# A change to a kernel

A Trainium2 kernel in raw Bass. Each change is traced through the code before it is run; then its result is given, and at the end why.

## The inputs

From the reference program:

~~~python
D_MODEL = 1024
BATCH = 1
SEQ = 256
DEPTH = 2
N_META = 16
BLOCK = 128
N_PAD = BLOCK - N_META
FOX_HEADS = 8
FOX_HEAD_DIM = D_MODEL // 16
FOX_WIDTH = FOX_HEADS * FOX_HEAD_DIM
GLA_HEADS = 4
GLA_WIDTH = D_MODEL // 2
GLA_DV = GLA_WIDTH // GLA_HEADS
GLA_DK = GLA_DV // 2
GLA_KWIDTH = GLA_HEADS * GLA_DK
GLA_GATE_RANK = 16
GLA_GATE_TEMP = 16.0
D_FF = ((8 * D_MODEL // 3 + 127) // 128) * 128
RMS_EPS = 1e-6
SPLIT_SIZES = (FOX_WIDTH, FOX_WIDTH, FOX_WIDTH, FOX_HEADS, GLA_KWIDTH, GLA_KWIDTH, GLA_WIDTH, GLA_GATE_RANK, GLA_WIDTH, D_MODEL, D_MODEL)
N_IN = 3 * FOX_WIDTH + FOX_HEADS + 2 * GLA_KWIDTH + 2 * GLA_WIDTH + GLA_GATE_RANK + 2 * D_MODEL
N_A_LAYERS = DEPTH // 2
N_B_LAYERS = DEPTH - N_A_LAYERS
MEM_TOKENS = 256
D_FF_2 = 2816
HEAD_DIM = 64
MEM_HEADS = 4
MEM_WIDTH = MEM_HEADS * HEAD_DIM
MLSTM_HEADS = 4
MLSTM_HEAD_DIM = 192
MLSTM_WIDTH = MLSTM_HEADS * MLSTM_HEAD_DIM
MLSTM_CHUNK = 128
CONV_WIDTH = 4
HEADS_PER_GROUP = 4
NUM_BUCKETS = 32
def setup_inputs(seed=0):
    out = dict(first_inputs(seed))
    for name, value in second_inputs(seed + 1).items():
        if name != "x":
            out[name + "_2"] = value
    return out
def setup_inputs(seed=0):
    import zlib
    import numpy as np
    out = dict(_drawn_inputs(seed))
    spreads = {}
    factors = {'g_gla_out': 2.799,
     'g_pre_ffn2': 3.656,
     'g_post_ffn2': 5.236,
     'ffn1_norm_2': 8.0,
     'ffn2_norm_2': 8.0,
     'mix_norm_2': 7.617,
     'mem_norm_2': 8.0,
     'mem_q_norm_2': 8.0,
     'mem_k_norm_2': 8.0,
     'a_h_norm_2': 41.966,
     'b_q_norm_2': 42.457,
     'kv_norm_2': 33.094,
     'kv_k_norm_2': 37.492,
     'rel_bias_2': 50.829}
    for name, (base, spread) in spreads.items():
        noise = np.random.default_rng([zlib.crc32(name.encode()), seed]).standard_normal(out[name].shape)
        drawn = base * np.exp(spread * noise) if base else spread * noise
        out[name] = __import__('jax').numpy.asarray(drawn.astype(out[name].dtype))
    for name, factor in factors.items():
        out[name] = (out[name] * factor).astype(out[name].dtype)
    return out
~~~

## The kernel

This version passes the check below. Parts that the changes do not touch are left out, as marked.

~~~python
import math
from contextlib import ExitStack
import numpy as np
import concourse.bass as bass
from concourse import mybir
F32 = mybir.dt.float32
F32R = mybir.dt.float32r
ALU = mybir.AluOpType
ACT = mybir.ActivationFunctionType
AX_X = mybir.AxisListType.X
P = 128
D = 1024
KD = D // P
SEQ = 256
N_META = 16
T1 = N_META + SEQ
DEPTH = 2
D_FF = 2816
NF = D_FF // P
EPS = 1e-6
NEG = -1e30
RING = 4
SLOT = 1024
LEAD = 3
TURNS = NF // 2
assert NF % 2 == 0 and RING == 4
UNITS_PER_LAYER = 192
UNITS = DEPTH * UNITS_PER_LAYER + 4 * 3 * NF + 49 + 12 + 20
assert UNITS_PER_LAYER % RING == 0
FOX_HEADS, HD = 8, 64
FOX_W = FOX_HEADS * HD
GLA_HEADS, GLA_DK, GLA_DV = 4, 64, 128
GLA_KW, GLA_W, GATE_RANK = GLA_HEADS * GLA_DK, GLA_HEADS * GLA_DV, 16
SUB = 16
N_SUB = T1 // SUB
SPLIT = (FOX_W, FOX_W, FOX_W, FOX_HEADS, GLA_KW, GLA_KW, GLA_W, GATE_RANK, GLA_W, D, D)
SPLIT_AT = [sum(SPLIT[:i]) for i in range(len(SPLIT))]
ML_HEADS, ML_DK = 4, 192
ML_W = ML_HEADS * ML_DK
MH = ML_DK // 2
MEM_W = 256
DIL_GROUPS = ((128, 1), (512, 4), (2048, 16))
DIL_HEADS = 4
DIL_W = 3 * DIL_HEADS * HD
BUCKETS, MAX_DIST = 32, 2048
TOK_TILES1 = [(0, 128), (128, 128), (256, 16)]
TOK_TILES2 = [(0, 128), (128, 128)]
CONST_W = [("ident", 128), ("mean1024", 128), ("mean128", 128), ("mean64", 128), ("mean192", 128), ("ones", T1),
           ("causal", 384), ("causalT", 256), ("pickd", 2 * 80), ("rep", GLA_HEADS * 128), ("blocks", 4 * 128),
           ("sel", 4 * 128)]
CONST_AT = {}
# ... lines 52 to 55 left out
CONST_N = _at
# ... lines 57 to 96 left out
    def __init__(self, name, eng, sem, spare):
        self.name, self.eng, self.sem = name, eng, sem
        self.n = 0
        self.open = False
        self.spare = spare
        self.loop = 0
        self.seen = {}
    def at(self, n):
        return (self.sem, self.loop, n)
    def now(self):
        return self.at(self.n)
    def wait(self, *toks):
        for tok in toks:
            if tok is None:
                continue
            sem, loop, n = tok
            if isinstance(loop, int) and loop + n <= 0:
                continue
            key = sem.name
            if self.seen.get(key, -10 ** 9) >= n:
                continue
            self.seen[key] = n
            self.eng.wait_ge(sem, loop + n)
            self.open = not isinstance(loop, int)
    def settle(self):
        if self.open:
            self.eng.sem_inc(self.spare, 1)
            self.open = False
    def tick(self, ins):
        ins.then_inc(self.sem, 1)
        self.n += 1
        return self.now()
class Ring:
    def __init__(self, nc, raw, hi, lo, full, hi_ready, lo_ready, used, spare):
        self.nc, self.raw, self.hi, self.lo = nc, raw, hi, lo
        self.full, self.hi_ready, self.lo_ready, self.used, self.spare = full, hi_ready, lo_ready, used, spare
        self.loads = self.splits = self.freed = 0
        self.loop = self.loop_slot = self.loop16 = 0
        self.hold = False
    def split(self, AC, VE, PO):
        n, slot = self.splits, self.splits % RING
        AC.wait((self.full[slot], self.loop16, 16 * (n // RING + 1)), (self.used, self.loop, n + 1))
        self.nc.scalar.activation(self.hi[:, slot, :], self.raw[:, slot, :], ACT.Copy).then_inc(self.hi_ready, 1)
        lane = PO if slot == RING - 1 else VE
        lane.wait((self.hi_ready, self.loop, n + 1))
        if lane is PO:
            lane.settle()
        lane.eng.tensor_tensor(self.lo[:, slot, :], self.raw[:, slot, :], self.hi[:, slot, :].bitcast(F32),
                               ALU.subtract).then_inc(self.lo_ready[slot], 1)
        self.splits += 1
    def catch_up(self, AC, VE, PO, count=None):
        while self.splits < min(self.loads + LEAD, self.limit) and count != 0:
            self.split(AC, VE, PO)
            count = None if count is None else count - 1
    def take(self, src, AC, VE, PO, rows=P):
        n, slot = self.loads, self.loads % RING
        a, b = src.shape[1], src.shape[2]
        def view(t):
            return t[0:rows, slot, 0:a * b].rearrange("p (a b) -> p a b", a=a)
        self.nc.sync.wait_ge(self.lo_ready[slot], self.loop_slot + n // RING + 1)
        if not isinstance(self.loop, int):
            self.nc.sync.sem_inc(self.spare, 1)
        self.nc.sync.dma_start(view(self.raw), src).then_inc(self.full[slot], 16)
        self.loads += 1
        if not self.hold:
            self.catch_up(AC, VE, PO)
        return dict(w=(view(self.hi), view(self.lo)), hi=(self.hi_ready, self.loop, n + 1),
                    lo=(self.lo_ready[slot], self.loop_slot, n // RING + 2))
    def release(self, ins):
        ins.then_inc(self.used, 1)
        self.freed += 1
        return (self.used, self.loop, RING + self.freed)
def program(nc, IN, out):
    ctx = ExitStack()
    with ctx:
        def sb(name, shape, dt=F32):
            return ctx.enter_context(nc.sbuf_tensor(name, shape, dt))
        def sem(name):
            return ctx.enter_context(nc.semaphore(name))
        bank = [ctx.enter_context(nc.psum_tensor(f"bank{i}", [P, 512], F32)) for i in range(8)]
# ... lines 177 to 189 left out
        gain2 = sb("gain2", [P, 80])
        gain3 = sb("gain3", [MH, 72])
        gcur = sb("gcur", [P, 56])
        small = sb("small", [P, 64])
        wau = sb("wau", [GATE_RANK, GLA_KW])
        def C(name):
            a, w = CONST_AT[name]
            return cst[:, a:a + w]
# ... lines 198 to 206 left out
        PE = Lane("pe", nc.tensor, sem("pe_done"), spare)
        AC = Lane("act", nc.scalar, sem("act_done"), spare)
        VE = Lane("dve", nc.vector, sem("dve_done"), spare)
        PO = Lane("pool", nc.gpsimd, sem("pool_done"), spare)
# ... lines 211 to 217 left out
        def ve(fn, toks, *a, **k):
            VE.wait(*toks)
            return VE.tick(getop(nc.vector, fn)(*a, **k))
        def po(fn, toks, *a, **k):
            PO.wait(*toks)
            PO.settle()
            return PO.tick(getop(nc.gpsimd, fn)(*a, **k))
        def getop(eng, fn):
            return {"tt": eng.tensor_tensor, "ts": eng.tensor_scalar, "copy": eng.tensor_copy, "memset": eng.memset,
                    "stt": nc.vector.scalar_tensor_tensor, "ttr": nc.vector.tensor_tensor_reduce,
                    "scan": nc.vector.tensor_tensor_scan, "rmax": nc.vector.reduce_max,
                    "recip": nc.vector.reciprocal}[fn]
        act_set = [None]
        def ac(toks, out_, in_, func, **k):
            if func in (ACT.Exp, ACT.Ln) and act_set[0] != "exp_ln":
                nc.scalar.preload_act_table_set("natural_log_exp_and_others")
                act_set[0] = "exp_ln"
            elif func in (ACT.Silu, ACT.Sigmoid):
                act_set[0] = func
            AC.wait(*toks)
            return AC.tick(nc.scalar.activation(out_, in_, func, **k))
        def mm(out_, lhsT, rhs, start, stop):
            return nc.tensor.matmul(out_, lhsT, rhs, start=start, stop=stop, skip_group_check=True)
        def rsqrt(dst, src, toks):
            t = ac(toks, dst, src, ACT.Ln, bias=eps[0:src.shape[0], :])
            t = ac([t], dst, dst, ACT.Exp, scale=-0.5)
            u = ry[0:src.shape[0], 0:src.shape[1]]
            t = ve("stt", [t, VE.now()], u, src, EPS, dst, ALU.add, ALU.mult)
            t = ve("stt", [t], u, u, -0.5, dst, ALU.mult, ALU.mult)
            return ve("stt", [t], dst, u, 1.5, dst, ALU.add, ALU.mult)
        def par_load(dst, src, toks=(), slow=False):
            PO.wait(*toks)
            PO.settle()
            if slow:
                with nc.allow_non_contiguous_dma(reason="a few small columns"):
                    nc.gpsimd.dma_start(dst, src).then_inc(par, 16)
            else:
                nc.gpsimd.dma_start(dst, src).then_inc(par, 16)
            par_n[0] += 16
        def par_all():
            return (par, par_n[1], par_n[0])
        def forget():
            for ln in lanes:
                ln.seen = {}
        def join(but=None):
            toks = [ln.now() for ln in lanes]
            for ln in lanes:
                if ln is not but:
                    ln.wait(*[t for t in toks if t[0] is not ln.sem])
        scopes = [0]
        class Scope:
            def __init__(self):
                self.stack = ExitStack()
                scopes[0] += 1
                self.id = scopes[0]
                self.count = 0
            def take(self, *shape, dt=F32):
                self.count += 1
                t = self.stack.enter_context(nc.sbuf_tensor(f"s{self.id}_{self.count}", [P] + list(shape), dt))
                return t[tuple([slice(None)] * (1 + len(shape)))]
            def pair(self, *shape):
                return self.take(*shape, dt=F32R), self.take(*shape, dt=F32R)
            def close(self):
                self.stack.close()
# ... lines 282 to 308 left out
        ident = C("ident")
        taken = [None] * 8
        def turn_rows(src, rows, t, dst, c0):
            for k in range(KD):
                b = 4 + k % 4
                PE.wait(taken[b])
                tk = PE.tick(nc.tensor.transpose(bank[b][:, 0:rows], src[0:rows, t, k * P:k * P + P], ident[0:rows, 0:rows]))
                taken[b] = ve("copy", [tk], dst[:, k, c0:c0 + rows], bank[b][:, 0:rows])
                h_tok[k] = taken[b]
# ... lines 318 to 321 left out
        for b, (src, rows, w, dst) in enumerate(((g1, 108, P, gain1), (g2, 78, P, gain2), (g3, 72, MH, gain3))):
# ... lines 323 to 330 left out
        xt = [[None] * KD, [None] * KD]
        def take(src, rows=P):
            return ring.take(src, AC, VE, PO, rows)
        def to_pair(dst, k, src, toks, gain=1.0):
            th = ac(toks, dst[0][k], src, ACT.Copy, scale=gain)
            tl = ve("stt", [th], dst[1][k], src, gain, dst[0][k].bitcast(F32), ALU.mult, ALU.subtract)
            return th, tl
        def squares(src, toks, cols, part, lane):
            c0, c1 = cols
            for k in part:
                if k == 0:
                    t = sum_tok[0] = ac([toks[k]], ssum[:, 0:c1 - c0], src[:, k, c0:c1], ACT.Square)
                else:
                    t = ac([toks[k], sq_free[k % 2]], sqb[:, k % 2, 0:c1 - c0], src[:, k, c0:c1], ACT.Square)
                    t = sq_free[k % 2] = sum_tok[0] = lane("tt", [t, sum_tok[0]], ssum[:, 0:c1 - c0], ssum[:, 0:c1 - c0], sqb[:, k % 2, 0:c1 - c0], ALU.add)
            return t
        sq_free = [None, None]
        sum_tok = [None]
        def stats(t, cols, b):
            c0, c1 = cols
            PE.wait(t, taken[b])
            t = PE.tick(mm(bank[b][:, 0:c1 - c0], C("mean1024"), ssum[:, 0:c1 - c0], True, True))
            rtok[0] = rsqrt(rst[:, c0:c1], bank[b][:, 0:c1 - c0], [t])
        def norm_in(gain, cols):
            c0, c1 = cols
            for k in range(KD):
                xt[0][k] = ac([h_tok[k]], xh[:, k, c0:c1], hT[:, k, c0:c1], ACT.Copy, scale=gain(k))
            for k in range(KD):
                xt[1][k] = ve("stt", [xt[0][k]], xl[:, k, c0:c1], hT[:, k, c0:c1], gain(k), xh[:, k, c0:c1].bitcast(F32),
                              ALU.mult, ALU.subtract)
        def products(out_, U, w, x, n_k=KD, start=True, stop=True, toks=None):
            passes = ((0, 0), (1, 0), (0, 1))
            for i, (a, b) in enumerate(passes):
                PE.wait(U["hi"] if i == 0 else U["lo"])
                for k in range(n_k):
                    if toks is not None and i != 1:
                        PE.wait(toks[b][k])
                    m = mm(out_, w(k, a), x(k, b), start and i == 0 and k == 0, stop and i == 2 and k == n_k - 1)
            return m
        def xin(cols):
            c0, c1 = cols
            return lambda k, part: (xh, xl)[part][:, k, c0:c1]
        def ffn(gate_src, up_src, down_src, cols, post, then):
            c0, c1 = cols
            T = c1 - c0
# ... lines 376 to 381 left out
            def half(src, i, toks=None):
                U = take(src)
                m = products(bank[i][:, 0:T], U, lambda k, part: U["w"][part][:, k, :], x, toks=toks)
                return ring.release(m)
            def part1(j, tg, tu):
                t1 = ve("tt", [tg, rtok[0]], sg[:, j, 0:T], bank[2 * j][:, 0:T], rst[:, c0:c1], ALU.mult)
                t2 = ac([t1], sg[:, j, 0:T], sg[:, j, 0:T], ACT.Silu)
                evac[j] = ve("tt", [tu, al_tok[j]], su[:, j, 0:T], bank[2 * j + 1][:, 0:T], rst[:, c0:c1], ALU.mult)
                return t2
            def part2(f, j, t):
                t = ve("tt", [t, evac[j]], su[:, j, 0:T], su[:, j, 0:T], sg[:, j, 0:T], ALU.mult)
                return ac([t], ah[:, f, c0:c1], su[:, j, 0:T], ACT.Copy)
            def part3(f, j, t):
                al_tok[j] = ve("tt", [t], al[:, f, c0:c1], su[:, j, 0:T], ah[:, f, c0:c1].bitcast(F32), ALU.subtract)
# ... lines 396 to 414 left out
            PER = {PE: 0, AC: 4, VE: 8}
# ... lines 416 to 447 left out
            LAST = RING
# ... lines 449 to 458 left out
            for f in range(2, NF - LAST):
                U = take(down_src(f))
# ... lines 461 to 493 left out
        def postnorm(done, gain, cols, y, then):
            c0, c1 = cols
            T = c1 - c0
# ... lines 497 to 510 left out
            ring.catch_up(AC, VE, PO)
        def columns(wd, a, w=P):
            return wd.rearrange("(k p) n -> p k n", p=P)[:, :, a:a + w]
        proj_bank = [0]
        def next_bank():
            b = proj_bank[0]
            proj_bank[0] = 1 - b
            PE.wait(taken[b])
            return b
        def project(U, x, T, M=P, c=0, last=True, toks=None):
            b = next_bank()
            m = products(bank[b][0:M, 0:T], U, lambda k, part: U["w"][part][:, k, c:c + M], x, toks=toks)
            return b, ring.release(m) if last else PE.tick(m)
        def turned_steps(items, zb, tiles, tb):
            VE.wait(PE.now(), VE.now())
            free = [None, None]
            pend = None
            for i, item in enumerate(list(items) + [None]):
# ... lines 529 to 550 left out
                yield
        def attention(units, bufs, s_banks, t_banks):
            SS, PP, PT, st = bufs
            p_free = [None, None]
            pt_free = [None, None]
            state = {}
            for i in range(len(units) + 2):
# ... lines 558 to 615 left out
                yield
        def drive(main, sides):
            sides = list(sides)
            def side_steps():
                for g in list(sides):
                    if next(g, sides) is sides:
                        sides.remove(g)
            for _ in main:
                side_steps()
            while sides:
                side_steps()
        def log_sigmoid(dst, z, scr, toks):
            t = ve("stt", toks, scr, z, -1.0, z, ALU.mult, ALU.max)
            t = ac([t], scr, scr, ACT.Exp, scale=-1.0)
            t = ac([t], scr, scr, ACT.Ln, bias=1.0)
            return ve("stt", [t], dst, z, 0.0, scr, ALU.min, ALU.subtract)
        cols1 = (0, T1)
        PER_LAYER = 4096
        w_in_at = dict(zip(("fq", "fk", "fv", "ff", "gq", "gk", "gv", "ga", "gr", "ma", "mb"), SPLIT_AT))
        def mixer1(L, then):
# ... lines 636 to 652 left out
            X = [sg[:, 0:2, :], ybuf[:, 5:7, :]]
            SS = [ybuf[:, 0, :], ybuf[:, 1, :]]
            PP = [lay.take(T1), lay.take(T1)]
            zb1 = (sqb[:, 0, :], sqb[:, 1, :])
            ptv = ybuf[:, 2:5, :].rearrange("p a b -> p (a b)")
            PT = [ptv[:, 0:384], ptv[:, 384:768]]
# ... lines 659 to 668 left out
            def load(name, a):
                return take(columns(w_in, w_in_at[name] + a))
            def halves(name, out_, toks=None):
                b = next_bank()
                for z in range(2):
                    U = take(columns(w_in, w_in_at[name])[:, 4 * z:4 * z + 4, :])
                    m = products(bank[b][:, 0:T1], U, lambda k, part: U["w"][part][:, k, :],
                                 lambda k, part: x(4 * z + k, part), n_k=4, start=z == 0, stop=z == 1,
                                 toks=None if toks is None else [tt[4 * z:4 * z + 4] for tt in toks])
                    t = ring.release(m)
                return b, t
            def main():
                b, t = halves("ga", None, xt)
                tq = squares(hT, h_tok, cols1, range(KD), ve)
                U = load("gq", 0)
# ... lines 684 to 732 left out
                def value(name, dst, s):
                    def done(t):
                        tk[name, s] = t
                    return (lambda: project(load(name, s * P), x, T1), rst[:, :],
                            [dst[:, i, s * P:s * P + P] for i in range(3)], done)
# ... lines 738 to 752 left out
            def gla():
                yield from gla_diag()
                yield from gla_levels()
                yield from gla_outputs()
# ... lines 757 to 781 left out
            def gla_levels():
                scr = ybuf[:, 5:7, :].rearrange("p a b -> p (a b)")[:, 0:512]
                e = X[0]
                H = range(GLA_HEADS)
                rows = lambda h: slice(64 * (h % 2), 64 * (h % 2) + 64)
                def prep(L):
# ... lines 788 to 798 left out
                    return ve("tt", [t], v(kz), v(gk), v(e), ALU.mult)
                def masked(level, first):
                    mask = C("blocks")[:, 128 * level:128 * level + 128].unsqueeze(1).unsqueeze(1).broadcast_to([P, 2, 2, P])
                    for b in range(2):
                        src = bank[4 + b][:, 0:512].rearrange("p (h i t) -> p h i t", h=2, i=2)
                        dst = at.rearrange("p (h b) (i t) -> p b h i t", b=2, i=2)[:, b, :, :, 0:P]
                        if first:
                            taken[4 + b] = t = ve("tt", [read_at], dst, src, mask, ALU.mult)
                        else:
                            s4 = scr.rearrange("p (h i t) -> p h i t", h=2, i=2)
                            taken[4 + b] = t = ve("tt", [read_at, VE.now()], s4, src, mask, ALU.mult)
                            t = ve("tt", [t], dst, dst, s4, ALU.add)
                    tk["at"] = t
# ... lines 812 to 874 left out
            def fox():
                units = []
                of_tok = {}
                def opener(pair, first):
                    def go():
                        if first:
                            PE.wait(taken[6])
                    return go
                def closer(pair, last):
                    def go(t):
                        if last:
                            taken[6] = to_pair(([ofp[0][:, pair, :]], [ofp[1][:, pair, :]]), 0, bank[6][:, 0:T1], [t])[1]
                    return go
                for pair in range(4):
                    for i, (t0, n) in enumerate(TOK_TILES1):
                        for hh in range(2):
                            h = 2 * pair + hh
                            W = t0 + n
# ... lines 893 to 910 left out
            for s in range(4):
                ts = []
                for z, (name, o) in enumerate((("w_fox_o", ofp), ("w_gla_o", ogp))):
                    U = take(quarter(IN[name][L], s))
# ... lines 915 to 931 left out
            for d in range(KD):
                U = take(columns(IN["w_out"][L], d * P))
# ... lines 934 to 938 left out
        def rows_of(wd, f):
            return wd.rearrange("(f a p) n -> f p a n", p=P, a=1)[f]
        def lazy(gen, tk, key):
            while key not in tk:
                yield
            yield from gen()
# ... lines 945 to 952 left out
        PAR_LAYER = 16 * 2
        AUG_LOADS = 4 + 2 * FOX_HEADS
        aug_loop = [0]
        nc.disable_value_cache = True
        with nc.Fori(0, DEPTH) as L:
# ... lines 958 to 966 left out
            for ln in lanes:
                ln.wait(*[o.at(entry[o]) for o in lanes if o is not ln])
            for k in range(KD):
                h_tok[k] = VE.at(entry[VE])
# ... lines 971 to 982 left out
            def gu1(name):
                w = IN[name][L].rearrange("(k p) n -> p k n", p=P)
                return [lambda i, j, c=c: w[:, :, bass.ds(i * (2 * P) + (c + j * P), P)] for c in (0, D_FF)]
# ... lines 986 to 1007 left out
        for ln in lanes:
            ln.wait(*[o.now() for o in lanes if o is not ln])
        for k in range(KD):
            h_tok[k] = None
        cols2 = (N_META, T1)
        T = SEQ
        keep = Scope()
        memR = keep.take(KD, T)
        k_sh = keep.take(6, T)
        v_sh = keep.take(2, DIL_W)
# ... lines 1018 to 1033 left out
        def gcol2(i):
            return lambda k: gain2[:, 8 * i + k:8 * i + k + 1]
        def ffn2(pre, l, then):
            wg = IN[pre + "_w_gate_2"][l].rearrange("(k p) n -> p k n", p=P)
            wu = IN[pre + "_w_up_2"][l].rearrange("(k p) n -> p k n", p=P)
            at = lambda w: (lambda i, j: w[:, :, bass.ds(i * (2 * P) + j * P, P)])
            ffn(at(wg), at(wu), lambda f: rows_of(IN[pre + "_w_down_2"][l], f), cols2, None, then)
        def headnorm_steps(items, zb, scaled=True):
            sb2 = [sqb[:, 0, 0:T], sqb[:, 1, 0:T]]
            pend = None
            out_free = [None, None]
            for i, (make, gaincol, dst) in enumerate(list(items) + [(None, None, None)]):
                new = None
                if make is not None:
                    z = i % 2
                    b, t = make()
                    if scaled:
                        t2 = taken[b] = ve("tt", [t, rtok[0], out_free[z]], zb[z], bank[b][:, 0:T], rst[:, N_META:T1], ALU.mult)
                    else:
                        t2 = taken[b] = ve("copy", [t, out_free[z]], zb[z], bank[b][:, 0:T])
                    t1 = ac([t2], sb2[z], zb[z], ACT.Square)
                    new = (z, t1, t2, gaincol, dst)
                if pend is not None:
                    z, t1, t2, gc, dst = pend
                    PE.wait(t1, taken[7])
                    t = PE.tick(mm(bank[7][:, 0:T], C("mean64"), sb2[z], True, True))
                    t = taken[7] = rsqrt(sb2[z], bank[7][:, 0:T], [t])
                    out_free[z] = t = ve("stt", [t, t2], dst, zb[z], gc, sb2[z], ALU.mult, ALU.mult)
                pend = new
                yield
        def memory_kv(l, mem, kmem, vmem, zb):
            for k in range(KD):
                to_pair(([mem[0][:, k, :]], [mem[1][:, k, :]]), 0, memR[:, k, :], [], gain2[:, 48 + 8 * l + k:49 + 8 * l + k])
            PE.wait(AC.now(), VE.now())
            xm = lambda k, part: mem[part][:, k, :]
            mk = lambda c: (lambda: project(take(columns(IN["w_mem_kv_2"][l], c * P)), xm, T))
            yield from headnorm_steps([(mk(c), gain2[:, 74 + l:75 + l], kmem[:, c, :]) for c in range(2)], zb, scaled=False)
            val = lambda s: (lambda: project(take(columns(IN["w_mem_kv_2"][l], MEM_W + s * P)), xm, T), None,
                             [vmem[:, i, s * P:s * P + P] for i in range(2)], lambda t: None)
            yield from turned_steps([val(s) for s in range(2)], zb, TOK_TILES2, 7)
        def memory_units(qmem, kmem, vmem, hm, tk_out):
            units = []
            def opener(pair, first):
                def go():
                    if first:
                        PE.wait(taken[6])
                return go
            def closer(pair, last):
                def go(t):
                    if last:
                        taken[6] = to_pair(([hm[0][:, pair, :]], [hm[1][:, pair, :]]), 0, bank[6][:, 0:T], [t])[1]
                return go
# ... lines 1086 to 1096 left out
        def free_bank_add(d, b, t):
            h_tok[d] = taken[b] = ve("tt", [t], hT[:, d, N_META:T1], bank[b][:, 0:T], hT[:, d, N_META:T1], ALU.add)
        def mixer2a():
# ... lines 1100 to 1110 left out
            WT = [[lay.take(T), lay.take(T)] for _ in range(2)]
# ... lines 1112 to 1114 left out
            R = slice(0, MH)
# ... lines 1116 to 1120 left out
            def main():
                U = take(columns(w_in, 4 * ML_W))
                tq = squares(hT, h_tok, cols2, range(KD), ve)
                b0, t0_ = project(U, x, T, last=False, toks=xt)
                b1, t1_ = project(U, x, T, M=P - 4, c=4)
                stats(tq, cols2, 7)
                taken[7] = VE.now()
                VE.wait(par_all(), rtok[0])
                for g, b, t in ((0, b0, t0_), (1, b1, t1_)):
                    t = taken[b] = ve("tt", [t], rowg[H4, g, :], bank[b][H4, 0:T], rst[H4, N_META:T1], ALU.mult)
                    tk["g", g] = ve("ts", [t], rowg[H4, g, :], rowg[H4, g, :], small[H4, g:g + 1], None, ALU.add)
                ci, cf, mu, em = (rowg[H4, x, :] for x in range(4))
                t = log_sigmoid(cf, cf, mu, [tk["g", 1]])
                t = ve("scan", [t], cf, C("ones")[H4, 0:T], cf, 0.0, ALU.mult, ALU.add)
                t = ve("tt", [t, tk["g", 0]], ci, ci, cf, ALU.subtract)
                t = ve("scan", [t], mu, C("ones")[H4, 0:T], ci, 0.0, ALU.mult, ALU.max)
                t = ve("tt", [t], em, cf, mu, ALU.add)
                tk["em"] = ac([t], em, em, ACT.Exp, scale=-1.0)
                tk["mu"] = ve("ts", [t], mu, mu, -1.0, None, ALU.mult)
                yield
                prev = [None, None]
                for i in range(16):
                    z = i % 2
                    b, t = project(take(columns(w_in, i * MH, MH)), x, T, M=MH)
                    t = taken[b] = ve("tt", [t, tz[z], prev[z]], xb[z][R, 3:3 + T], bank[b][R, 0:T], rst[R, N_META:T1], ALU.mult)
                    tap = lambda j: gain3[:, 8 + 16 * j + i:9 + 16 * j + i]
                    y = qk[R, i, :]
                    t = ac([t], y, xb[z][R, 0:T], ACT.Copy, scale=tap(0))
                    for j in range(1, 4):
                        t = ve("stt", [t], y, xb[z][R, j:j + T], tap(j), y, ALU.mult, ALU.add)
                    prev[z] = t
                    tk["qk", i] = ac([t], y, y, ACT.Silu)
                    yield
                def value(s):
                    def done(t):
                        if s == 5:
                            tk["v"] = t
                    return (lambda: project(take(columns(w_in, 2 * ML_W + s * P)), x, T), rst[:, N_META:T1],
                            [v[:, i, s * P:s * P + P] for i in range(2)], done)
                yield from turned_steps([value(s) for s in range(6)], (xb[0][:, 0:T], xb[1][:, 0:T]), TOK_TILES2, 7)
                for i in range(8):
                    b, t = project(take(columns(w_in, 3 * ML_W + i * MH, MH)), x, T, M=MH)
                    t = taken[b] = ve("tt", [t], og[R, i, :], bank[b][R, 0:T], rst[R, N_META:T1], ALU.mult)
                    t = ac([t], og[R, i, :], og[R, i, :], ACT.Exp, scale=-1.0)
                    t = ve("ts", [t], og[R, i, :], og[R, i, :], 1.0, None, ALU.add)
                    tk["o", i] = ve("recip", [t], og[R, i, :], og[R, i, :])
                    yield
                z2 = (xb[0][:, 0:T], xb[1][:, 0:T])
                mk = lambda c: (lambda: project(take(columns(w_in, 4 * ML_W + 2 * ML_HEADS + c * P)), x, T))
                yield from headnorm_steps([(mk(c), gain2[:, 72:73], qmem[:, c, :]) for c in range(2)], z2)
                yield from memory_kv(0, memp, kmem, vmem, z2)
            def cells():
                for _ in range(17):
                    yield
                PE.wait(tk["mu"], taken[6])
                for i, (c0, n) in enumerate(TOK_TILES2):
                    m = nc.tensor.transpose(bank[6][:, 4 * i:4 * i + 4], rowg[H4, 0, c0:c0 + n], ident[0:4, 0:4])
                t = PE.tick(m)
                tcs = taken[6] = ve("copy", [t], small[:, 16:24], bank[6][:, 0:8])
                wt_free = [None, None]
                for h in range(ML_HEADS):
                    z = h % 2
                    sel = C("sel")[H4, h * P:h * P + P]
                    PE.wait(tk["em"], tk["mu"], taken[2])
                    t = PE.tick(mm(bank[2][:, 0:T], sel, rowg[H4, 2, :], True, True))
                    PE.wait(taken[3], tk["qk", 2 * h + 1], tk["qk", 8 + 2 * h + 1])
                    kq = [bank[3][:, 0:T], bank[3][:, T:T + P]]
                    for s, (s0, n) in enumerate(TOK_TILES2):
                        for c in range(2):
                            m = mm(kq[s], qk[R, 8 + 2 * h + c, s0:s0 + n], qk[R, 2 * h + c, s0:T], c == 0, c == 1)
                    tp = PE.tick(m)
                    w0, w1 = (WT[z][s][:, s0:T] for s, (s0, n) in enumerate(TOK_TILES2))
                    te = []
                    for s, (s0, n) in enumerate(TOK_TILES2):
                        w = (w0, w1)[s]
                        t1 = taken[2] = ve("stt", [t, tcs, wt_free[z]], w, bank[2][:, s0:T], small[:, 16 + 4 * s + h:17 + 4 * s + h],
                                           C("causalT")[:, 0:T - s0], ALU.add, ALU.min)
                        te.append(ac([t1], w, w, ACT.Exp))
                    for s in range(2):
                        w = (w0, w1)[s]
                        tw = ve("stt", [te[s], tp], w, w, ML_DK ** -0.5, kq[s], ALU.mult, ALU.mult)
                    taken[3] = tw
                    yield
                    while "v" not in tk:
                        yield
                    PE.wait(tw)
                    PE.wait(tk["v"], taken[4], taken[5], taken[7])
                    def sums(o, lhs):
                        mm(o[R, 0:T], lhs(0), WT[z][0][:, 0:T], True, False)
                        return mm(o[R, P:T], lhs(1), WT[z][1][:, P:T], False, True)
                    sums(bank[4], lambda s: v[:, s, h * ML_DK:h * ML_DK + MH])
                    sums(bank[5], lambda s: v[:, s, h * ML_DK + MH:h * ML_DK + ML_DK])
# ... lines 1213 to 1215 left out
                    PE.wait(taken[6])
                    t = PE.tick(mm(bank[6][R, 0:T], sel[:, 0:MH], rowg[H4, 3, :], True, True))
                    den = tmp[R, 2, :]
                    t = taken[6] = ac([t, VE.now()], den, bank[6][R, 0:T], ACT.Copy)
                    t = taken[7] = ac([tn], tmp[R, 0, :], bank[7][R, 0:T], ACT.Abs)
                    t = ve("tt", [t], den, den, tmp[R, 0, :], ALU.max)
                    t = ve("recip", [t], den, den)
                    cell = [sg[R, 0, 0:T], sg[R, 1, 0:T]]
                    taken[4] = ve("tt", [t, c_free[0]], cell[0], bank[4][R, 0:T], den, ALU.mult)
                    taken[5] = tc = ve("tt", [t], cell[1], bank[5][R, 0:T], den, ALU.mult)
                    yield
                    sq = [WT[z][0][R, 0:T], WT[z][1][R, 0:T]]
                    for c in range(2):
                        t = ac([tc, tn], sq[c], cell[c], ACT.Square)
                        PE.wait(t, taken[6])
                        m = mm(bank[6][R, 0:T], C("mean192")[R, 0:MH], sq[c], c == 0, c == 1)
                    wt_free[z] = t = PE.tick(m)
                    t = taken[6] = rsqrt(den, bank[6][R, 0:T], [t])
                    for c in range(2):
                        i = 2 * h + c
                        while ("o", i) not in tk:
                            yield
                        t1 = ve("stt", [t, tc], cell[c], cell[c], gain3[:, i:i + 1], den, ALU.mult, ALU.mult)
                        t1 = ve("tt", [t1, tk["o", i]], og[R, i, :], og[R, i, :], cell[c], ALU.mult)
                        to_pair(([cellp[0][R, i, :]], [cellp[1][R, i, :]]), 0, og[R, i, :], [t1])
                        c_free[0] = VE.now()
                    yield
            c_free = [None]
            drive(main(), [cells()])
            hmt = {}
            bufs = ([WT[0][0], WT[0][1]], [WT[1][0], WT[1][1]], [xb[0][:, 0:T], xb[1][:, 0:T]], small[:, 8:16])
            join()
            for _ in attention(memory_units(qmem, kmem, vmem, hm, hmt), bufs, (2, 3), (4, 5)):
                pass
            w_out = IN["a_w_out_2"][0]
            PE.wait(AC.now(), VE.now())
            for s in range(4):
                UM = take(w_out[ML_W:D, s * 256:s * 256 + 256].rearrange("(k p) n -> p k n", p=P))
# ... lines 1254 to 1257 left out
                ring.release(m)
                for c in range(2):
                    d = 2 * s + c
                    U = take(w_out[0:ML_W, d * P:d * P + P].rearrange("(k p) n -> p k n", p=MH), rows=MH)
                    m = products(bank[bs[c]][:, 0:T], U, lambda k, part: U["w"][part][:, k, :],
                                 lambda k, part: cellp[part][R, k, :], start=False)
                    free_bank_add(d, bs[c], ring.release(m))
            lay.close()
        def shared_kv():
            w_kv = IN["w_kv_2"]
            x = xin(cols2)
            lay = Scope()
            zb = (lay.take(T), lay.take(T))
            make = first_of(lambda c: take(columns(w_kv, c * P)), x)
            for i, _ in enumerate(headnorm_steps([(make(c), gain2[:, 77:78], k_sh[:, c, :]) for c in range(6)], zb)):
                pass
            val = lambda s: (lambda: project(take(columns(w_kv, DIL_W + s * P)), x, T), rst[:, N_META:T1],
                             [v_sh[:, i, s * P:s * P + P] for i in range(2)], lambda t: None)
            for _ in turned_steps([val(s) for s in range(6)], zb, TOK_TILES2, 7):
                pass
            lay.close()
        def first_of(unit, x):
            def make(c):
                def go():
                    if c == 0:
                        U = unit(0)
                        tq = squares(hT, h_tok, cols2, range(KD), ve)
                        r = project(U, x, T, toks=xt)
                        stats(tq, cols2, 7)
                        taken[7] = VE.now()
                        return r
                    return project(unit(c), x, T)
                return go
            return make
        bias_rows = IN["scratch"]
        def mixer2b():
            lay = Scope()
            q = lay.take(8, T)
            bias = lay.take(12, T)
            hd = lay.pair(6, T)
            hm = lay.pair(2, T)
            kmem = lay.take(2, T)
            vmem = lay.take(2, 256)
            memp = lay.pair(KD, T)
            SS = [lay.take(3 * T), lay.take(3 * T)]
            PP = [lay.take(3 * T)] * 2
            PT = [lay.take(3 * T), lay.take(3 * T)]
            ohv = lay.take(1536)[0:BUCKETS + 1, :]
            x = xin(cols2)
            tab = small[0:BUCKETS + 1, 32:44]
            t = po("memset", [], small[:, 32:44], NEG)
            par_load(small[0:BUCKETS, 32:44], IN["rel_bias_2"], [t])
            par_load(ohv, IN["onehot"])
            PE.wait(par_all())
            tabb = [rst2[0:BUCKETS + 1, 0:P], rst2[0:BUCKETS + 1, P:2 * P]]
            VE.wait(par_all())
            row = lambda h, toks: ve("ts", toks, tabb[h % 2], C("ones")[0:BUCKETS + 1, 0:P], small[0:BUCKETS + 1, 32 + h:33 + h],
                                     None, ALU.mult)
            tt = row(0, [])
            for h in range(12):
                g = h // 4
                b = next_bank()
                last, tt = tt, row(h + 1, [PE.now()]) if h < 11 else None
                PE.wait(last)
                t = PE.tick(mm(bank[b][:, :], tabb[h % 2], ohv[:, 512 * g:512 * g + 512], True, True))
                st = bias[:, 2 * (h % 6):2 * (h % 6) + 2, :].rearrange("p a b -> p (a b)")
                if h >= 6:
                    AC.wait((s_bias, 0, 16 * 6))
                taken[b] = ac([t], st, bank[b][:, :], ACT.Copy)
                nc.scalar.wait_ge(AC.sem, AC.n)
                nc.scalar.dma_start(bias_rows[h], st).then_inc(s_bias, 16)
            PO.wait((s_bias, 0, 16 * 12))
            for h in range(12):
                src = bias_rows[h].rearrange("p u -> (p u)")[0:P * 511].rearrange("(p u) -> p u", u=511)[:, 127:127 + T]
                par_load(bias[:, h, :], src)
            tk_bias = par_all()
            make = first_of(lambda c: take(columns(IN["b_w_q_2"][0], c * P)), x)
            zb = (SS[0][:, 0:T], SS[1][:, 0:T])
            items = [(make(c), gain2[:, 76:77] if c < 6 else gain2[:, 73:74], q[:, c, :]) for c in range(8)]
            for _ in headnorm_steps(items, zb):
                pass
            for _ in memory_kv(1, memp, kmem, vmem, zb):
                pass
            join()
            for b in range(8):
                taken[b] = None
            VE.wait(tk_bias)
            for hh_ in range(DIL_HEADS):
                for i, (t0, n) in enumerate(TOK_TILES2):
                    W = t0 + n
                    z = i
                    rows = slice(64 * (hh_ % 2), 64 * (hh_ % 2) + 64)
                    pair = hh_ // 2
                    PE.wait(AC.now(), VE.now())
                    for g in range(3):
                        m = mm(bank[g][0:n, 0:W], q[rows, 2 * g + pair, t0:t0 + n], k_sh[rows, 2 * g + pair, 0:W], True, True)
                    t = PE.tick(m)
                    for g in range(3):
                        tt = ve("tt", [t], SS[z][:, g * W:g * W + W], bank[g][:, 0:W], bias[:, 4 * g + hh_, T - W:T], ALU.add)
                    mx, nm, den, rd = (small[:, 8 + x:9 + x] for x in range(4))
                    t = ve("rmax", [tt], mx, SS[z][:, 0:3 * W], AX_X)
                    t = ve("ts", [t], nm, mx, -1.0, None, ALU.mult)
                    t = ac([t, PE.now()], PP[z][:, 0:3 * W], SS[z][:, 0:3 * W], ACT.Exp, bias=nm, accum_out=den)
                    t = ve("recip", [t], rd, den)
                    t = ve("ts", [t], PP[z][:, 0:3 * W], PP[z][:, 0:3 * W], rd, None, ALU.mult)
                    PE.wait(t)
                    ns = W // P
                    for s in range(3 * ns):
                        m = nc.tensor.transpose(bank[4 + s // 4][:, (s % 4) * P:(s % 4) * P + P], PP[z][:, s * P:s * P + P], ident)
                    t = PE.tick(m)
                    nt = 3 * ns
                    tc = ac([t], PT[z][:, 0:min(nt, 4) * P], bank[4][:, 0:min(nt, 4) * P], ACT.Copy)
                    if nt > 4:
                        tc = ac([], PT[z][:, 4 * P:nt * P], bank[5][:, 0:(nt - 4) * P], ACT.Copy)
                    PE.wait(tc, taken[6], taken[7], taken[3])
                    for g in range(3):
                        o = (bank[6], bank[7], bank[3])[g]
                        for s in range(ns):
                            m = mm(o[rows, t0:t0 + n], v_sh[:, s, (4 * g + hh_) * HD:(4 * g + hh_) * HD + HD],
                                   PT[z][:, (g * ns + s) * P:(g * ns + s) * P + P], s == 0, s == ns - 1)
                    t = PE.tick(m)
                    if hh_ % 2 == 1 and i == 1:
                        for g in range(3):
                            o = (bank[6], bank[7], bank[3])[g]
                            taken[(6, 7, 3)[g]] = to_pair(([hd[0][:, 2 * g + pair, :]], [hd[1][:, 2 * g + pair, :]]), 0, o[:, 0:T], [t])[1]
            join()
            for b in range(8):
                taken[b] = None
            hmt = {}
            bufs = ([SS[0], SS[1]], [PP[0][:, 0:T], PP[0][:, T:2 * T]], PT, small[:, 8:16])
            for _ in attention(memory_units(q[:, 6:8, :], kmem, vmem, hm, hmt), bufs, (2, 3), (4, 5)):
                pass
            PE.wait(AC.now(), VE.now())
            for d in range(KD):
                b, t = project(take(columns(IN["b_w_out_2"][0], d * P)),
                               lambda k, part: hd[part][:, k, :] if k < 6 else hm[part][:, k - 6, :], T)
                free_bank_add(d, b, t)
            lay.close()
        def then(i):
            return lambda: norm_in(gcol2(i), cols2)
        then(0)()
        ffn2("ffn1", 0, then(4))
        join(but=PE)
        mixer2a()
        then(2)()
        join(but=PE)
        ffn2("ffn2", 0, then(8))
        join(but=PE)
        shared_kv()
        then(1)()
        join(but=PE)
        ffn2("ffn1", 1, then(5))
        join(but=PE)
        mixer2b()
        then(3)()
        join(but=PE)
        ffn2("ffn2", 1, lambda: None)
        join()
        lay = Scope()
        obuf = lay.take(2, D)
        for i in range(2):
            ov = obuf[:, i, :]
            for k in range(KD):
                b = k % 4
                PE.wait(h_tok[k], taken[b] if i or k >= 4 else None)
                t = PE.tick(nc.tensor.transpose(bank[b][:, 0:P], hT[:, k, N_META + i * P:N_META + i * P + P], ident))
                taken[b] = ve("copy", [t], ov[:, k * P:k * P + P], bank[b][:, 0:P])
            nc.sync.wait_ge(VE.sem, VE.n)
            nc.sync.dma_start(out[0, i * P:i * P + P, :], ov).then_inc(s_out, 16)
        nc.sync.wait_ge(s_out, 32)
# ... lines 1428 to 1430 left out
_SHAPE = (1, SEQ, D)
def kernel(**inputs):
    import numpy as _np
    import concourse.bacc as _bacc
    from concourse import mybir as _mybir
    from concourse.bass_utils import run_bass_kernel_spmd as _run
    nc = _bacc.Bacc("TRN2", target_bir_lowering=False, num_devices=1)
    arrays, args = {}, {}
# ... lines 1439 to 1441 left out
    for name, value in given.items():
        a = _np.ascontiguousarray(value)
        arrays[f"in_{name}"] = a
        args[name] = nc.dram_tensor(f"in_{name}", a.shape, _mybir.dt.from_np(a.dtype), kind="ExternalInput").ap()
    args["scratch"] = nc.dram_tensor("bias_scratch", (12, P, 512), F32).ap()
    out = nc.dram_tensor("out_0", _SHAPE, F32, kind="ExternalOutput").ap()
# ... lines 1448 to 1451 left out
~~~

## The check

Each version is built for the chip and then run in the instruction-level simulator with its race detector on. The run must end, and the outputs must be finite and agree with the reference within bounds. A version can fail by a data race, a semaphore race, a deadlock, NaN or inf, wrong values, a read of memory that it has not written, or a refusal by the build. The simulator fills memory that was never written with NaN and refuses most reads of bytes that still belong to an earlier tile.

## Change 1, to the kernel above

~~~diff
--- before.py
+++ after.py
@@ -1300,9 +1300,10 @@
             vmem = lay.take(2, 256)
             memp = lay.pair(KD, T)
             SS = [lay.take(3 * T), lay.take(3 * T)]
-            PP = [lay.take(3 * T)] * 2
+            PP = [lay.take(3 * T), lay.take(3 * T)]
             PT = [lay.take(3 * T), lay.take(3 * T)]
-            ohv = lay.take(1536)[0:BUCKETS + 1, :]
+            ohb = lay.take(1536)
+            ohv = ohb[0:BUCKETS + 1, :]
             x = xin(cols2)
             tab = small[0:BUCKETS + 1, 32:44]
             t = po("memset", [], small[:, 32:44], NEG)
@@ -1331,55 +1332,75 @@
                 src = bias_rows[h].rearrange("p u -> (p u)")[0:P * 511].rearrange("(p u) -> p u", u=511)[:, 127:127 + T]
                 par_load(bias[:, h, :], src)
             tk_bias = par_all()
-            make = first_of(lambda c: take(columns(IN["b_w_q_2"][0], c * P)), x)
-            zb = (SS[0][:, 0:T], SS[1][:, 0:T])
-            items = [(make(c), gain2[:, 76:77] if c < 6 else gain2[:, 73:74], q[:, c, :]) for c in range(8)]
-            for _ in headnorm_steps(items, zb):
-                pass
-            for _ in memory_kv(1, memp, kmem, vmem, zb):
-                pass
-            join()
-            for b in range(8):
-                taken[b] = None
-            VE.wait(tk_bias)
-            for hh_ in range(DIL_HEADS):
-                for i, (t0, n) in enumerate(TOK_TILES2):
-                    W = t0 + n
-                    z = i
-                    rows = slice(64 * (hh_ % 2), 64 * (hh_ % 2) + 64)
-                    pair = hh_ // 2
-                    PE.wait(AC.now(), VE.now())
-                    for g in range(3):
-                        m = mm(bank[g][0:n, 0:W], q[rows, 2 * g + pair, t0:t0 + n], k_sh[rows, 2 * g + pair, 0:W], True, True)
-                    t = PE.tick(m)
-                    for g in range(3):
-                        tt = ve("tt", [t], SS[z][:, g * W:g * W + W], bank[g][:, 0:W], bias[:, 4 * g + hh_, T - W:T], ALU.add)
-                    mx, nm, den, rd = (small[:, 8 + x:9 + x] for x in range(4))
-                    t = ve("rmax", [tt], mx, SS[z][:, 0:3 * W], AX_X)
-                    t = ve("ts", [t], nm, mx, -1.0, None, ALU.mult)
-                    t = ac([t, PE.now()], PP[z][:, 0:3 * W], SS[z][:, 0:3 * W], ACT.Exp, bias=nm, accum_out=den)
-                    t = ve("recip", [t], rd, den)
-                    t = ve("ts", [t], PP[z][:, 0:3 * W], PP[z][:, 0:3 * W], rd, None, ALU.mult)
-                    PE.wait(t)
-                    ns = W // P
-                    for s in range(3 * ns):
-                        m = nc.tensor.transpose(bank[4 + s // 4][:, (s % 4) * P:(s % 4) * P + P], PP[z][:, s * P:s * P + P], ident)
-                    t = PE.tick(m)
-                    nt = 3 * ns
-                    tc = ac([t], PT[z][:, 0:min(nt, 4) * P], bank[4][:, 0:min(nt, 4) * P], ACT.Copy)
-                    if nt > 4:
-                        tc = ac([], PT[z][:, 4 * P:nt * P], bank[5][:, 0:(nt - 4) * P], ACT.Copy)
-                    PE.wait(tc, taken[6], taken[7], taken[3])
-                    for g in range(3):
-                        o = (bank[6], bank[7], bank[3])[g]
-                        for s in range(ns):
-                            m = mm(o[rows, t0:t0 + n], v_sh[:, s, (4 * g + hh_) * HD:(4 * g + hh_) * HD + HD],
-                                   PT[z][:, (g * ns + s) * P:(g * ns + s) * P + P], s == 0, s == ns - 1)
-                    t = PE.tick(m)
-                    if hh_ % 2 == 1 and i == 1:
+            order = [0, 2, 4, 1, 3, 5, 6, 7]
+            make = first_of(lambda c: take(columns(IN["b_w_q_2"][0], order[c] * P)), x)
+            zb = (ohb[:, 0:T], ohb[:, T:2 * T])
+            VE.wait(PE.now())
+            q_done = {}
+            def main():
+                items = [(make(i), gain2[:, 76:77] if c < 6 else gain2[:, 73:74], q[:, c, :]) for i, c in enumerate(order)]
+                for n, _ in enumerate(headnorm_steps(items, zb)):
+                    if n in (3, 6):
+                        q_done[n // 3 - 1] = VE.now()
+                    yield
+                yield from memory_kv(1, memp, kmem, vmem, zb)
+            def dilated():
+                units = [(h, i) for h in range(DIL_HEADS) for i in range(2)]
+                p_free, pt_free, ready = [None, None], [None, None], {}
+                outs = ((6, 0), (6, T), (5, 0))
+                for x in range(len(units) + 2):
+                    if x < len(units):
+                        h, i = units[x]
+                        pair, rows = h // 2, slice(64 * (h % 2), 64 * (h % 2) + 64)
+                        while pair not in q_done:
+                            yield
+                        z = x % 2
+                        t0, n = TOK_TILES2[i]
+                        W = t0 + n
+                        sc = [bank[2][:, 0:W], bank[2][:, T:T + W], bank[3][:, 0:W]]
+                        PE.wait(q_done[pair], taken[2], taken[3])
                         for g in range(3):
-                            o = (bank[6], bank[7], bank[3])[g]
-                            taken[(6, 7, 3)[g]] = to_pair(([hd[0][:, 2 * g + pair, :]], [hd[1][:, 2 * g + pair, :]]), 0, o[:, 0:T], [t])[1]
+                            m = mm(sc[g], q[rows, 2 * g + pair, t0:t0 + n], k_sh[rows, 2 * g + pair, 0:W], True, True)
+                        t = PE.tick(m)
+                        VE.wait(tk_bias, p_free[z])
+                        for g in range(3):
+                            tt = ve("tt", [t], SS[z][:, g * W:g * W + W], sc[g], bias[:, 4 * g + h, T - W:T], ALU.add)
+                        taken[2] = taken[3] = tt
+                        mx, nm, den, rd = (small[:, 8 + 4 * z + y:9 + 4 * z + y] for y in range(4))
+                        t = ve("rmax", [tt], mx, SS[z][:, 0:3 * W], AX_X)
+                        t = ve("ts", [t], nm, mx, -1.0, None, ALU.mult)
+                        t = ac([t, p_free[z]], PP[z][:, 0:3 * W], SS[z][:, 0:3 * W], ACT.Exp, bias=nm, accum_out=den)
+                        t = ve("recip", [t], rd, den)
+                        ready[x] = ve("ts", [t], PP[z][:, 0:3 * W], PP[z][:, 0:3 * W], rd, None, ALU.mult)
+                    if 0 <= x - 1 < len(units):
+                        z = (x - 1) % 2
+                        nt = 3 * (units[x - 1][1] + 1)
+                        PE.wait(ready[x - 1], taken[4], taken[3])
+                        for c in range(nt):
+                            o = bank[4][:, c * P:c * P + P] if c < 4 else bank[3][:, T + (c - 4) * P:T + (c - 3) * P]
+                            m = nc.tensor.transpose(o, PP[z][:, c * P:c * P + P], ident)
+                        t = p_free[z] = PE.tick(m)
+                        first = min(nt, 4) * P
+                        taken[4] = tc = ac([t, pt_free[z]], PT[z][:, 0:first], bank[4][:, 0:first], ACT.Copy)
+                        if nt > 4:
+                            taken[3] = tc = ac([], PT[z][:, 4 * P:nt * P], bank[3][:, T:T + (nt - 4) * P], ACT.Copy)
+                        ready[x - 1] = tc
+                    if 0 <= x - 2 < len(units):
+                        h, i = units[x - 2]
+                        pair, rows = h // 2, slice(64 * (h % 2), 64 * (h % 2) + 64)
+                        z, ns, t0 = (x - 2) % 2, i + 1, TOK_TILES2[i][0]
+                        PE.wait(ready[x - 2], taken[5], taken[6])
+                        for g, (b, c) in enumerate(outs):
+                            for k in range(ns):
+                                m = mm(bank[b][rows, c + t0:c + t0 + P], v_sh[:, k, (4 * g + h) * HD:(4 * g + h) * HD + HD],
+                                       PT[z][:, (g * ns + k) * P:(g * ns + k) * P + P], k == 0, k == ns - 1)
+                        t = pt_free[z] = PE.tick(m)
+                        if h % 2 == 1 and i == 1:
+                            for g, (b, c) in enumerate(outs):
+                                taken[b] = to_pair(([hd[0][:, 2 * g + pair, :]], [hd[1][:, 2 * g + pair, :]]), 0,
+                                                   bank[b][:, c:c + T], [t])[1]
+                    yield
+            drive(main(), [dilated()])
             join()
             for b in range(8):
                 taken[b] = None
~~~

### Trace

1. The diff, hunk by hunk.
- Hunk 1: `PP` becomes two tiles; the 1536-column tile is named `ohb`, with `ohv` its first 33 partitions.
- Hunk 2a: `order` permutes the q columns; `zb` moves from `SS` into `ohb[:, 0:512]`; `VE.wait(PE.now())` is added; `main()` runs `headnorm_steps` and `memory_kv` on banks 0, 1, 7 and sets `q_done`.
- Hunk 2b: `dilated()` is a three-stage pipeline: scores in banks 2, 3, transposes in banks 4, 3, outputs in banks 6, 5; statistics in `small[:, 8:16]`.
- Removed: the first `join()`, the reset of `taken`, `PE.wait(AC.now(), VE.now())` per unit, `PE.now()` on the Exp.

2. Space. The new `PP` tile is 768 × 4 = 3072 bytes per partition. Does the scope still fit? The tiles of `mixer2b` in columns: q 2048, bias 3072, hd 3072, hm 1024, kmem 512, vmem 512, memp 4096, SS 1536, PP 1536, PT 1536, ohb 1536: 20480 columns, 81920 bytes, up from 78848. `keep` holds 2048 + 1536 + 1536 columns, 20480 bytes. The global tensors are allocated in left-out lines, so the total cannot be formed and the question stays open.

3. Column order. `make(i)` loads column block `order[i]` and the destination is `q[:, c, :]` with `c = order[i]`; the gain follows `c < 6`. `first_of` keys on index 0, still the first item, so `squares` and `stats` run first. The mapping agrees.

4. `q_done`. On trip n, `headnorm_steps` finishes item n−1 and yields. At n = 3 items 0..2 are written: c = 0, 2, 4, which is `2 * g + pair` for pair 0; key 3 // 3 − 1 = 0. At n = 6 items 3..5 give c = 1, 3, 5; key 1. The final `stt` into `dst` is a VE tick, so `VE.now()` covers it and `PE.wait(q_done[pair], ...)` orders the score reads.

5. `zb` in `ohb`. `ohv` is read by the twelve bias matmuls, each a `PE.tick`; the added `VE.wait(PE.now())` precedes the first VE write to `zb`. The DMA fill of `ohv` is covered by `VE.wait(par_all())`. All 128 partitions of `zb[z]` are written by the `tt` or `copy` before the Square reads them. `turned_steps` uses `zb` in left-out lines; it opens with `VE.wait(PE.now(), VE.now())`.

6. Removed `join()` and `taken` reset. `taken[2..6]` now keep tokens from before `mixer2b`, and `join(but=PE)` precedes `mixer2b`. The last readers of banks 2 to 6 before that lie in `ffn`, left out. Is PE ordered after them? The first score waits `q_done[0]`, a VE tick later than all earlier VE work, and VE had waited on AC in the `join`. `k_sh` and `v_sh` were written in `shared_kv`, several joins earlier; the same token chain covers them. `bias` is covered by `VE.wait(tk_bias, ...)`.

7. Banks 2 and 3, run by hand. x = 0: W = 128, scores at bank 2 columns 0:128 and 256:384, bank 3 0:128. x = 1: W = 256, bank 2 0:256 and 256:512, bank 3 0:256; all within 512. Each matmul is a single start-stop group, and the Trainium skill, "PSUM — Partial Sum Buffer", states that a first matmul clears bits over the bank but not data, so `sc[0]` survives `sc[1]`. At x = 2 the scores set `taken[3] = tt`; the transposes of unit 1 (nt = 6) wait `taken[3]`, write bank 3 256:512, and the ACT copy sets `taken[3] = tc`. At x = 3 the scores wait that `tc`. At x = 8 only stages two and three run, with `taken[3]` from unit 7's adds. The second copy has no tokens, yet ACT already waited `t` for the first copy. No two engines meet on bank 3. Bank 4 follows `taken[4]`.

8. SS, PP, PT, statistics. `SS[z]` at unit x overwrites what the Exp of x−2 read; VE's `recip` of x−2 waited on that Exp. `p_free[z]` is set in stage two at iteration x−1 for unit x−2, same z, and the Exp waits on it. `pt_free[z]`: the copy for unit u runs at iteration u+1; the output matmuls of unit u−2 ran at iteration u and set `pt_free` for that z. Same-engine overwrites: the adds and `rmax` of unit x overwrite `SS[z]` and `mx` read on VE at x−2; VE waited on its own later ticks (`[tt]`, `[t]`) in between. `den` is rewritten by the Exp, which waits on the `ts` of unit x, later on VE than the `recip` of x−2. Columns 8:12 and 12:16 stay clear of 32:44.

9. Outputs. Groups per unit are issued g by g and closed before the next. Bank 6 holds g = 0 at t0..t0+128 and g = 1 at 256+t0; a later start clears bits of finished groups only. With ns = 2, k = 1 accumulates directly after its own k = 0. Units 0..3 fill rows 0:64, 64:128 and both tiles, so `bank[b][:, c:c + T]` is fully written at x = 5 and x = 9. PT index `g * ns + k` matches the SS layout `g * W`, and `bias[..., T - W:T]` is unchanged.

10. The evacuation. The loop issues ACT copy g0 (bank 6, 0:256, waits `t`), VE `stt` g0 (bank 6, 0:256, waits `th`), then ACT copy g1 (bank 6, 256:512, waits `[t]`, already seen). Nothing orders ACT g1 against VE g0: both are released when ACT g0 ends, and both read bank 6 on all quadrants. Before the change, g0, g1 and g2 used banks 6, 7, 3, so these reads fell on separate banks. The Trainium skill, "PSUM — Partial Sum Buffer", states that a ScalarE read with a VectorE read on one bank and quadrant collides even on disjoint columns. This is a bank conflict, first at x = 5. For the write side, `taken[6]` ends as VE g1's token, which covers all four readers before unit 4's matmuls.

11. Deadlock and ring. Every token waited on in `dilated()` belongs to an instruction emitted earlier; `dilated()` makes no `take`, so the unit count is unchanged. `drive` finishes the side after `main` if steps of it are left. Banks 0, 1, 7 of `main` are disjoint from 2 to 6. All PSUM reads are single inputs on VE or ACT.

12. Weighing. The unordered ACT and VE reads of bank 6 in step 10 exist on every schedule and are new with this packing; whether the detector reports a read against a read on disjoint columns is the uncertainty. The 3 KiB growth could refuse the build earlier, but no printed total supports it. The forecast is a PSUM bank conflict on bank 6 at the first evacuation.

Verdict before the run: it fails with a data race (chance of passing: 36 in 100).

### Result

The version failed with a data race.

~~~text
PsumBankConflict: PSUM bank conflict (core 0): DVE READ(bank6) and the earlier Activation READ(bank6) both use PSUM bank 6, partitions 0-31, and nothing orders them: the earlier instruction is Activation instruction #1815 and engine DVE is only synchronized with Activation instructions through #1814.
Prior Instruction I-19994 : ACT Activation out=[dt.float32r@s12_3_set+512:[[1536, 128], [1, 256]]] in=[dt.float32@bank6_set+256:[[512, 128], [1, 256]], 0, 1, 0] func=ActivationFunctionType.Copy  update:S[act_done]++1
Current Instruction I-19993 : DVE TensorScalarPtr wait:S[act_done]>=8659 out=[dt.float32r@s12_4_set:[[1536, 128], [1, 256]]] in=[dt.float32@bank6_set:[[512, 128], [1, 256]], 1, dt.float32@s12_3_set:[[1536, 128], [1, 256]]] op0=AluOpType.mult reverse0=False op1=AluOpType.subtract reverse1=False apply_transpose=False is_tensor_scalar_addr=False is_scalar_tensor_tensor=True is_tensor_tensor_scan=False negate_second_output=False  update:S[dve_done]++1
~~~

## Trying a fix

Step 10 found it: Activation #1815 reads `bank6_set+256` for g = 1; the DVE read of `bank6_set` for g = 0 waits only `act_done>=8659`, which reaches #1814. The g = 1 ACT copy must wait for the g = 0 VE token, already held in `taken[b]`.

~~~diff
--- before.py
+++ after.py
@@ -1399,5 +1399,5 @@
                             for g, (b, c) in enumerate(outs):
                                 taken[b] = to_pair(([hd[0][:, 2 * g + pair, :]], [hd[1][:, 2 * g + pair, :]]), 0,
-                                                   bank[b][:, c:c + T], [t])[1]
+                                                   bank[b][:, c:c + T], [t, taken[b]])[1]
                     yield
             drive(main(), [dilated()])
~~~

At g = 1 `taken[6]` is the VE token of g = 0, so the two bank 6 reads are ordered. At g = 0 and g = 2 it is a token from before this evacuation, one PE has already waited for, so no wait points forward and no cycle arises. No space or tick count changes. The second evacuation runs the same loop and is cured too. A fault in the later interleaving with `memory_kv`, or in left-out `turned_steps`, remains possible but unlikely. Chance of passing: 88 in 100.

The patched version passed the check.

The run confirms that the patched version passes the check, both evacuations included; it was not run on a chip. The patch cures the fault: the ACT copy of g = 1 now waits for the VE `stt` of g = 0. It gives up the overlap of those two instructions and no part of the change. Issuing g = 2, in bank 5, between them could keep ACT work beside that `stt`, with the same token still needed; no run tested that order.

## Why change 1 failed

The Trainium skill, "PSUM — Partial Sum Buffer", gives the rule: two engines on one bank and quadrant collide, read against read and disjoint columns included. It gives status 1004 and mostly wrong data for colliding readers, so on a chip the run would meet that error whenever the two reads overlap in time (not run on a chip). Before the change the groups sat in banks 6, 7 and 3, so only the ordered pair within one `to_pair` shared a bank.

The trace in hindsight. The forecast was right, and step 10 decided it. The result settles the doubt of step 12: the detector reports a read against a read on disjoint columns. It also settles step 2, since the build accepted the extra 3072 bytes. Steps 2, 5 (`turned_steps`) and 6 (`ffn`) rested on left-out lines; the patched version changes none of them and passes. The message fixes the trip: the ACT copy writes `s12_3_set+512`, block `2 * g + pair` = 2 of `hd[0]` with g = 1, so pair = 0 and x = 5, as step 10 said. The trace named no second fault, and the run of the patched version showed none.

To carry over. When a change packs two outputs into one PSUM bank, check that every two accesses to it by different engines, reads included, are ordered or lie in different quadrants; disjoint columns do not separate them. Where ACT and then VE read each output, as here, the pair to look for is the ACT read of the second output against the VE read of the first.
